# A change to a kernel

A Trainium2 kernel in Tile. Each change is traced through the code before it is run; then its result is given, and at the end why.

## The inputs

From the reference program:

~~~python
D_MODEL = 2048
BATCH = 1
SEQ = 256
DEPTH = 2
HEAD_DIM = 128
MIX_WIDTH = 2048
Q_BLOCK = 128
ROPE_THETA = 10000.0
EPS = 1e-6
MASKED = -1e30
FORCED = 1e9
NSA_HEADS = 8
NSA_KV_GROUPS = 2
NSA_CMP_LEN = 32
NSA_CMP_STRIDE = 16
NSA_CMP_HIDDEN = 256
NSA_SEL_LEN = 64
NSA_SEL_TOPN = 16
NSA_WINDOW = 512
DIFF_HEADS = 4
DIFF_QK_DIM = 64
DIFF_V_DIM = 128
DSA_HEADS = 12
DSA_KV_HEADS = 4
IDX_HEADS = 16
IDX_DIM = 64
DSA_TOPK_MAX = 256
MEM_HEADS = 4
MEM_LEN = 256
EVEN_SPLITS = (
    NSA_HEADS * HEAD_DIM,
    6 * NSA_KV_GROUPS * HEAD_DIM,
    NSA_HEADS * 3,
    NSA_HEADS * HEAD_DIM,
    DIFF_HEADS * 2 * DIFF_QK_DIM,
    DIFF_HEADS * 2 * DIFF_QK_DIM,
    DIFF_HEADS * DIFF_V_DIM,
    DIFF_HEADS * DIFF_V_DIM,
    MEM_HEADS * HEAD_DIM,
    MEM_HEADS * HEAD_DIM,
)
EVEN_IN = sum(EVEN_SPLITS)
ODD_IN = sum(ODD_SPLITS)
DEPTH_2 = 1
POOL_WIDTH = 1024
POOL_WINDOWS = (2, 4, 8, 16)
POOL_GROUPS = len(POOL_WINDOWS)
POOL_GROUP = POOL_WIDTH // POOL_GROUPS
def setup_inputs(seed=0):
    out = dict(first_inputs(seed))
    for name, value in second_inputs(seed + 1).items():
        if name != "x":
            out[name + "_2"] = value
    return out
def setup_inputs(seed=0):
    import zlib
    import numpy as np
    out = dict(_drawn_inputs(seed))
    spreads = {}
    factors = {'norm_gain': 3.049,
     'mem_norm_gain': 8.0,
     'mem_qk_gain': 8.0,
     'nsa_qk_gain': 8.0,
     'diff_qk_gain': 5.539,
     'diff_lambda': 7.103,
     'diff_subln_gain': 6.381,
     'dsa_qk_gain': 8.0,
     'g_mix_2': 4.806,
     'g_cross_2': 8.0,
     'g_mem_2': 8.0,
     'g_ffn_2': 64.0,
     'g_final_2': 7.839}
    for name, (base, spread) in spreads.items():
        noise = np.random.default_rng([zlib.crc32(name.encode()), seed]).standard_normal(out[name].shape)
        drawn = base * np.exp(spread * noise) if base else spread * noise
        out[name] = __import__('jax').numpy.asarray(drawn.astype(out[name].dtype))
    for name, factor in factors.items():
        out[name] = (out[name] * factor).astype(out[name].dtype)
    return out
~~~

## The kernel

This version passes the check below. Parts that the changes do not touch are left out, as marked.

~~~python
from collections import deque
from contextlib import ExitStack
import numpy as np
import concourse.bass as bass
import concourse.tile as tile
from concourse import mybir
from concourse._compat import with_exitstack
F32 = mybir.dt.float32
F32R = mybir.dt.float32r
BF = mybir.dt.bfloat16
I32 = mybir.dt.int32
U32 = mybir.dt.uint32
AF = mybir.ActivationFunctionType
OP = mybir.AluOpType
AX = mybir.AxisListType
PSUM = bass.MemoryType.PSUM
# ... lines 17 to 24 left out
def _const_layout():
    items = [("ident", 128), ("cos128", 256), ("sin128", 256), ("cos64", 128), ("sin64", 128),
             ("cmpc", 128), ("cmps", 128), ("cmpmask", 30), ("causal", 128), ("inv", 16), ("fold", 30),
# ... lines 28 to 34 left out
def _constants():
# ... lines 36 to 42 left out
    for dim, nm in ((128, "128"), (64, "64")):
        half = dim // 2
        e = -np.arange(half, dtype=np.float32) / np.float32(half)
        inv = (10000.0 ** e.astype(np.float64)).astype(np.float32)
        ang = (np.arange(256, dtype=np.float32)[:, None] * inv[None, :]).astype(np.float64)
# ... lines 48 to 51 left out
        if dim == 128:
            last = (np.arange(15) * 16 + 31).astype(np.float32)
            ang = (last[:, None] * inv[None, :]).astype(np.float64)
# ... lines 55 to 71 left out
    inv = (500000.0 ** e.astype(np.float64)).astype(np.float32)
    put("inv", np.broadcast_to(inv, (128, 16)))
# ... lines 74 to 86 left out
class Flow:
# ... lines 88 to 92 left out
    def add(self, gen):
        p = Piece(gen)
        self.side.append(p)
        return p
    def pump(self, n=None):
        ready = []
        for p in self.side:
            if p.ready():
                ready.append(p)
# ... lines 102 to 113 left out
    def need(self, *pieces):
        while not all(p.done for p in pieces):
            assert self.pump(), "side work waits for work that is not there"
        return pieces[0].value if len(pieces) == 1 else [p.value for p in pieces]
@with_exitstack
def stack_kernel(ctx: ExitStack, tc: tile.TileContext, io):
# ... lines 120 to 122 left out
    sp = ctx.enter_context(tc.tile_pool(name="sp", bufs=4))
    hp = ctx.enter_context(tc.tile_pool(name="hp", bufs=8))
    W = {"pool": ctx.enter_context(tc.tile_pool(name="wp", bufs=1)), "raw": 4, "hi": 2, "lo": 2}
    lay = ctx.enter_context(ExitStack())
    lc = lay.enter_context(tc.tile_pool(name="lc", bufs=1))
    gp = lc.tile([128, 7, KT], F32, name="gp")
    nc.sync.dma_start(gp, io["gains_p"])
# ... lines 130 to 134 left out
    identb = lc.tile([128, 128], BF, name="identb")
    causb = lc.tile([128, 128], BF, name="causb")
# ... lines 137 to 142 left out
    def load_consts():
        nc.sync.dma_start(ident, io["consts"][:, :128])
        nc.sync.dma_start(mg, io["mem_gain_p"])
        nc.sync.dma_start(cst, io["consts"][:, 128:C_OFF["dmul"][0]])
# ... lines 147 to 151 left out
    def mm(out, lhsT, rhs, start, stop):
        nc.tensor.matmul(out, lhsT=lhsT, rhs=rhs, start=start, stop=stop, skip_group_check=True)
    def raw_block(src, pool=None):
        n = src.shape[1]
        if pool is None:
            raw = W["pool"].tile([128, 1024], F32, name="wr", bufs=W["raw"])[:, :n]
# ... lines 158 to 161 left out
    def split_block(src, lo_eng=None, pool=None, into=None):
        n = src.shape[1]
        raw = raw_block(src, pool)
        hi = into[0] if into else W["pool"].tile([128, 1024], F32R, name="wh", bufs=W["hi"])[:, :n]
        nc.scalar.activation(hi, raw, AF.Copy)
        lo = into[1] if into else W["pool"].tile([128, 1024], F32R, name="wl", bufs=W["lo"])[:, :n]
        (lo_eng or nc.vector).tensor_tensor(lo, raw, hi.bitcast(F32), op=OP.subtract)
# ... lines 169 to 180 left out
    def split_T(t, src, gain):
        if gain is None:
            nc.scalar.activation(t[:, 0, :], src, AF.Copy)
            nc.vector.tensor_tensor(t[:, 1, :], src, t[:, 0, :].bitcast(F32), op=OP.subtract)
        else:
            nc.scalar.activation(t[:, 0, :], src, AF.Copy, scale=gain)
# ... lines 187 to 197 left out
    class Acts:
# ... lines 199 to 203 left out
        def new(self):
            if len(self.T) % 2 == 0:
                self.two = self.pair()
            self.T.append(self.two[:, len(self.T) % 2])
# ... lines 208 to 210 left out
    def chunk_in(A, row, bank):
        c = len(A.T) // 4
        for kk in range(2):
            pt = bank(4)
            for j in range(2):
                for tb in range(2):
                    w = (2 * kk + j) * 128
                    nc.tensor.transpose(pt[:, 2 * j + tb, :], row[tb][:, w:w + 128], ident)
# ... lines 219 to 221 left out
        for tb in range(2):
            junk = sp.tile([128, 512], BF, name="junk", bufs=1)
            nc.scalar.activation(junk, row[tb], AF.Square, accum_out=A.ss[:, tb, c:c + 1])
# ... lines 225 to 228 left out
    def proj_N(blks, T, psum, order=None):
        P = [psum.tile([128, 512], F32, name="pp") for _ in range(2)]
# ... lines 231 to 246 left out
    def proj_T(blks, T, psum, bc, dst):
        out = []
        for u in range(2):
            P = [psum.tile([128, 512], F32, name="pp") for _ in range(2)]
# ... lines 251 to 263 left out
            for c in range(2):
                nc.scalar.activation(o[:, c, :], P[c][:, 256:], AF.Copy)
                nc.vector.tensor_tensor(o[:, c, :], o[:, c, :], P[c][:, :256], op=OP.add)
            nc.gpsimd.tensor_tensor(o, o, bc[:, None, :].to_broadcast([128, 2, 256]), op=OP.mult)
            out.append(o)
        return out
    def proj_small(src, n, hT, bank):
        hi, lo = [], []
        per = 1024 // n
        P = bank()[:n, :256]
        k = 0
        while k < KT:
# ... lines 276 to 284 left out
    def blocks(name, c):
        a = io[name]
        return [a[c, b] for b in range(a.shape[1])]
    def warm_up(bank):
        wa = lc.tile([128, 512], BF, name="wa")
        nc.vector.memset(wa, 0.0)
        wb = lc.tile([128, 1], F32, name="wb")
        nc.scalar.activation(wb, ones, AF.Copy)
        ps = bank()
        for _ in range(12):
            mm(ps, wa[:, :128], wa, True, True)
    with lay:
        W["yp"] = lay.enter_context(tc.tile_pool(name="yp", bufs=5))
# ... lines 298 to 303 left out
        main = {"raw", "dv", "zr", "th", "xc", "xT", "vs", "vw", "kTs", "kTw", "rows", "rawT"}
# ... lines 305 to 312 left out
        def evac_N(P, rstd, name="raw"):
            out = []
            for tb in range(2):
                r = t2(name)
                nc.scalar.activation(r, P[tb], AF.Copy, scale=rstd[:, tb:tb + 1])
                out.append(r)
            return out
        def head_rms(raw, nh, dim):
            ss = lc.tile([128, 8], F32, name="hss", bufs=4)
            for h in range(nh):
                junk = sp.tile([128, 512], BF, name="junk", bufs=1)
# ... lines 324 to 345 left out
        def transpose4(dst, src, nt, scale=None):
# ... lines 347 to 349 left out
            if scale is None:
                nc.scalar.activation(dst, pt[:, :nt, :], AF.Copy)
            else:
                nc.scalar.activation(dst, pt[:, :nt, :], AF.Copy, scale=scale)
        def softmax_rows(S, n, W, sc, mult=None):
# ... lines 355 to 357 left out
            if isinstance(sc, float):
# ... lines 359 to 363 left out
            for j in range(n):
                s = sc if isinstance(sc, float) else sc[:, j:j + 1]
                if mult is None:
                    nc.scalar.activation(p[:, j, :W], S[:, j, :W], AF.Exp, bias=nb[:, j:j + 1], scale=s,
                                         accum_out=l[:, j:j + 1])
                else:
                    nc.scalar.activation(p[:, j, :W], S[:, j, :W], AF.Exp, bias=nb[:, j:j + 1], scale=s)
# ... lines 371 to 378 left out
        def prob_T(pT, p, n, nsb, tb):
# ... lines 380 to 383 left out
            nc.scalar.activation(pT[:, :n, :nsb, tb * 128:(tb + 1) * 128],
                                 pt[:, :n * nsb, :].rearrange("p (j s) t -> p j s t", j=n), AF.Copy)
        def g_attn_head(qs, ks, sc, masks, causal, mult=None):
            pT = t4("pT").rearrange("p (j s t) -> p j s t", j=2, s=2)
            for tb in range(2):
                W = 128 * (tb + 1) if causal else 256
# ... lines 390 to 413 left out
        def z_in(blks, A):
            out = []
            for z in proj_T(blks, A.T, pp, A.bc, lambda u: t2p("zr")):
                th = t2p("th")
                nc.scalar.activation(th, z, AF.Tanh, scale=0.5)
                nc.vector.scalar_tensor_tensor(th, th, 1.0, z, op0=OP.add, op1=OP.mult)
                out.append(th)
# ... lines 421 to 444 left out
        def out_proj(name, Y, src, dst, nxt):
            for c in range(4):
                row = []
                for tb in range(2):
                    t = t2("xc")
                    nc.sync.dma_start(t, src[:, tb, c * 512:(c + 1) * 512])
                    row.append(t)
                P = proj_N(blocks(name, c), Y, pp, Y.order)
                for tb in range(2):
                    nc.vector.tensor_tensor(row[tb], row[tb], P[tb], op=OP.add)
                    nc.sync.dma_start(dst[:, tb, c * 512:(c + 1) * 512], row[tb])
                chunk_in(nxt, row, bank)
        def g_prep(raw, dst, nh, dim, cg=None, sg=None, q_scale=None, rows_scale=False, scale=None, nt=4, rot=None):
            for tb in range(2):
# ... lines 459 to 475 left out
                transpose4(dst[:, :, tb * 128:(tb + 1) * 128], src, nt, scale=scale)
# ... lines 477 to 479 left out
        def mem_kv(layer, A, src=None):
            P = proj_N(blocks("w_mem", 2 * layer), src or A.T, pp)
            if src:
                src.scale()
            raw = evac_N(P, A.rstd)
            kT = heads4("mkT")
            pk = fl.add(g_prep(raw, kT, 4, 128, rows_scale=True, scale=mgain[:, layer:layer + 1]))
            P = proj_N(blocks("w_mem", 2 * layer + 1), A.T, pp)
            v = t4("mv").rearrange("p (s c) -> p s c", s=2)
            for tb in range(2):
                nc.scalar.activation(v[:, tb, :], P[tb], AF.Copy, scale=A.rstd[:, tb:tb + 1])
            return kT, v, pk
        def mem_q(blks, A, mem):
# ... lines 493 to 498 left out
            kT, v, pk = mem
            def pair(hh):
                hs = (2 * hh, 2 * hh + 1)
                yield [pq, pk]
# ... lines 503 to 507 left out
        class FromT:
# ... lines 509 to 512 left out
            def load(self):
                if self.n < 8:
# ... lines 515 to 517 left out
                    self.xs.append(t)
                    self.n += 1
            def __getitem__(self, k):
                while len(self.A.T) <= k:
# ... lines 522 to 535 left out
            def scale(self):
# ... lines 537 to 545 left out
        def layer0(la, xdst, nxt):
            M, X = Acts(MG), Acts(NG)
            mem0 = mem_kv(0, M, FromT(M, io["memT"], load_consts))
            xt = FromT(X, io["xT"])
            pe = la.tile([128, 2, 32], F32, name="pe")
            nc.sync.dma_start(pe, io["cmp_pe"])
            w2 = la.tile([128, 2, 2, 128], F32, name="w2")
            nc.sync.dma_start(w2, io["cmp_w2"])
            rows = t2("rows")
            nc.sync.dma_start(rows, io["rows"][:, :512].to_broadcast([128, 512]))
            rows2 = t2("rows")
            nc.sync.dma_start(rows2, io["rows"][:, 512:1024].to_broadcast([128, 512]))
            xt.scale()
# ... lines 559 to 565 left out
            for nm, o in (("s", 256), ("w", 384), ("q", 0)):
                cg = la.tile([128, 2, 128], F32, name="cg" + nm)
                sg = la.tile([128, 2, 128], F32, name="sg" + nm)
                gain_tables(cg, sg, c128, s128, rows[:, R_NSA + o:R_NSA + o + 128], 2, 128)
# ... lines 570 to 572 left out
            gain_tables(cgc, sgc, con("cmpc", 15)[:, None, :], con("cmps", 15)[:, None, :],
                        rows[:, R_NSA + 128:R_NSA + 256], 1, 128)
# ... lines 575 to 582 left out
            for i in range(2):
                junk = sp.tile([128, 512], BF, name="junk", bufs=1)
# ... lines 585 to 594 left out
            for kv, rawT in enumerate(proj_T(W_(2), X.T, pp, X.bc, lambda u: t2p("rawT"))):
# ... lines 596 to 603 left out
                blk.append(b)
            kcT = la.tile([128, 2, 15], F32, name="kcT")
            vc = la.tile([15, 2, 128], F32, name="vc")
            def compress(kv):
                ph = bank()[:, :256]
                for i in range(8):
                    w = raw_block(io["cmp_w1"][kv, i])
# ... lines 611 to 613 left out
                    for _ in range(3):
                        yield
                part = t2("cpart")[:, :256]
                nc.scalar.activation(part, ph, AF.Copy)
# ... lines 618 to 623 left out
                nc.scalar.activation(hz, pt[:, :2, :30], AF.Copy)
                nc.scalar.activation(th, hz, AF.Tanh, scale=0.5)
# ... lines 626 to 639 left out
                for g in range(2):
                    junk = sp.tile([128, 512], BF, name="junk", bufs=1)
# ... lines 642 to 654 left out
            def kv_sw(c, nm):
                P = proj_N(W_(c), X.T, pp)
                kT[nm], vv[nm] = t2p("kT" + nm), t2p("v" + nm)
                raw = [t2("raw") for _ in range(2)]
                for tb in range(2):
                    nc.scalar.activation(raw[tb][:, :256], P[tb][:, :256], AF.Copy, scale=rstd[:, tb:tb + 1])
                    nc.scalar.activation(vv[nm][:, tb, :], P[tb][:, 256:], AF.Copy, scale=rstd[:, tb:tb + 1])
# ... lines 662 to 681 left out
            def g_diff(tb):
                yield dP
                W = 128 * (tb + 1)
                t = slice(tb * 128, (tb + 1) * 128)
                o = t2("don").rearrange("p (h d) -> p h d", h=4)
                for hp2 in range(2):
                    ps, rls = [], []
                    for j in range(2):
# ... lines 690 to 696 left out
                        ps.append(p)
                        rls.append(rl)
# ... lines 699 to 711 left out
                    nc.scalar.activation(aT[:, :n, :], pt[:, :n, :], AF.Copy)
# ... lines 713 to 727 left out
            def g_gates(Pg):
# ... lines 729 to 731 left out
                for tb in range(2):
# ... lines 733 to 735 left out
                    nc.scalar.activation(zg, pt[:, 0, :24], AF.Copy, scale=rstd[:, tb:tb + 1])
                    nc.scalar.activation(zg, zg, AF.Tanh, scale=0.5)
# ... lines 738 to 762 left out
            def g_nsa_head(h, wait):
# ... lines 764 to 766 left out
                for tb in range(2):
                    W = 128 * (tb + 1)
# ... lines 769 to 783 left out
            def g_nsa_out(h0, pc, heads):
                yield [pc]
# ... lines 786 to 790 left out
                nc.scalar.activation(pcT, pt[:15].rearrange("p (h b) t -> p h (b t)", h=2), AF.Copy)
# ... lines 792 to 805 left out
            def g_zb(zb, on):
                ys = []
                for tb in range(2):
                    th = t2("qro")
                    nc.scalar.activation(th, zb[tb], AF.Tanh, scale=0.5)
# ... lines 811 to 814 left out
                    ys.append(th)
# ... lines 816 to 835 left out
            gP = fl.add(g_gates(proj_small(io["w_ag"], 24, X.T, bank)))
            nsa_q(1)
            pc = fl.add(g_cprob(cP + qP + [gP]))
            nos = []
            for h0 in range(0, 8, 2):
                hd = [fl.add(g_nsa_head(h, [kP["s"], kP["w"], gP, qP[h // 4]])) for h in (h0, h0 + 1)]
                nos.append(fl.add(g_nsa_out(h0, pc, hd)))
# ... lines 843 to 851 left out
            out_proj("w_out0", Y, io["x"], xdst, nxt)
            return mem1
        def layer1(la, X, mem1, xsrc, xdst, nxt):
            rstd, rbc = X.rstd, X.bc
            rows = t2("rows")
            nc.sync.dma_start(rows[:, :256], io["rows"][:, R_DSA:R_DSA + 256].to_broadcast([128, 256]))
# ... lines 858 to 862 left out
            for o in (0, 128):
                cg = la.tile([128, 2, 128], F32, name=f"cg{o}")
                sg = la.tile([128, 2, 128], F32, name=f"sg{o}")
                gain_tables(cg, sg, c128, s128, rows[:, o:o + 128], 2, 128)
                tabs.append((cg, sg))
# ... lines 868 to 870 left out
            def index_q(c):
                raw = evac_N(proj_N(W_(c), X.T, pp), rstd)
                iqT.append(heads4("iqT"))
                iP.append(fl.add(g_prep(raw, iqT[c], 8, 64, c64, s64)))
# ... lines 875 to 877 left out
            def g_index_k(Pg):
                nc.vector.tensor_copy(ikT, Pg)
                yield
                for tb in range(2):
# ... lines 882 to 885 left out
                    nc.scalar.activation(ik, pt[:, 0, :80], AF.Copy, scale=rstd[:, tb:tb + 1])
# ... lines 887 to 897 left out
            iP.append(fl.add(g_index_k(proj_small(io["w_ik"], 80, X.T, bank))))
            index_q(1)
            selb = la.tile([128, 2, 256], BF, name="selb")
            def g_index(tb):
                yield iP
                t = slice(tb * 128, (tb + 1) * 128)
                W = 128 * (tb + 1)
                acc = la.tile([128, 256], F32, name="acc", bufs=2)
                for hh in range(8):
                    Ss = []
                    for j in range(2):
# ... lines 909 to 911 left out
                        Ss.append(S)
# ... lines 913 to 966 left out
        def mixer(ap2, X, xsrc, xdst, X2, nxt):
            rstd = X.rstd
            posi = lc.tile([128, 2], I32, name="posi", bufs=1)
            nc.sync.dma_start(posi, io["pos"])
            posf = lc.tile([128, 2], F32, name="posf", bufs=1)
            nc.vector.tensor_copy(posf, posi)
            ang = lc.tile([128, 2, 16], F32, name="ang", bufs=1)
            for tb in range(2):
                nc.vector.tensor_scalar(ang[:, tb, :], con("inv"), posf[:, tb:tb + 1], None, op0=OP.mult)
            cs = ap2.tile([128, 2, 2, 16], F32, name="cs")
            for f, shift in ((0, 0.25), (1, 0.0)):
# ... lines 978 to 985 left out
                if f == 0:
                    nc.vector.tensor_scalar(rr, rr, float(np.float32(np.pi / 2)), None, op0=OP.add)
# ... lines 988 to 991 left out
            nc.sync.dma_start(dmul, io["consts"][:, o:o + 512].rearrange("p (t s) -> p t s", t=2))
            dmask = ap2.tile([128, 2, 256], BF, name="dmask")
            nc.vector.tensor_scalar(dmask, dmul, 0.0, NEG, op0=OP.is_equal, op1=OP.mult)
            psc = ap2.tile([128, 8], F32, name="psc")
            nc.sync.dma_start(psc, io["pool_scale"])
            Y = Mixed(4, 5, 6, 7, 0, 1, 2, 3)
            def part_rope(raw, tb):
# ... lines 999 to 1001 left out
                cb = cs[:, tb, 0, None, :].to_broadcast([128, 4, 16])
                sb = cs[:, tb, 1, None, :].to_broadcast([128, 4, 16])
                for u in range(2):
                    nc.vector.tensor_tensor(a[:, :, 16 * u:16 * u + 16], r3[:, :, 16 * u:16 * u + 16], cb, op=OP.mult)
# ... lines 1006 to 1036 left out
            def pool_in(c):
                pv = evac_N(proj_N(W_(c), X.T, pp), rstd, "dv")
                return pv, raw_block(io["w_pool"][c])
            def g_pool(g, pv, wpl):
                bm = t2p("bm")
                o = C_OFF["pool"][0] + g * 512
                nc.sync.dma_start(bm, io["consts"][:, o:o + 512].rearrange("p (s t) -> p s t", s=2))
# ... lines 1044 to 1051 left out
                nc.scalar.activation(mx, ps, AF.Copy)
# ... lines 1053 to 1072 left out
            ckT = ap2.tile([128, 4, 256], F32, name="ckT")
            cv = ap2.tile([128, 2, 512], F32, name="cv")
            cqT = ap2.tile([128, 4, 256], F32, name="cqT")
            M2 = Acts(GMEM, lambda: t4("mhT").bitcast(F32R).rearrange("p (k a t) -> p k a t", k=2, a=2))
            FromT(M2, io["mem2T"]).scale()
            proj_T(blocks("w_cross", 0), M2.T, pp, M2.bc, lambda u: ckT[:, 2 * u:2 * u + 2, :])
            proj_T(blocks("w_cross", 2), X2.T, pp, X2.bc, lambda u: cqT[:, 2 * u:2 * u + 2, :])
            Y = Mixed(0, 1)
            def g_cross(hh):
                hs = (2 * hh, 2 * hh + 1)
                pT = yield from g_attn_head([cqT[:, h, :] for h in hs], [ckT[:, h, :] for h in hs],
                                            lambda tb: SCALE, None, False)
                yield [cvP]
                o = yield from g_attn_out(
                    pT, [(lambda sb, h=h: cv[:, sb, h * 128:(h + 1) * 128]) for h in hs], False)
                yield
                for j in range(2):
                    Y.put(2 * hh + j, o[:, j, :])
            cvP = Piece(None)
            for hh in range(2):
                Y.add([2 * hh, 2 * hh + 1], g_cross(hh))
            P = proj_N(blocks("w_cross", 1), M2.T, pp)
            for tb in range(2):
                nc.scalar.activation(cv[:, tb, :], P[tb], AF.Copy, scale=M2.rstd[:, tb:tb + 1])
            cvP.done = True
            out_proj("w_co", Y, xdst, xsrc, nxt)
        warm_up(bank)
        xd0, xd1 = io["xd0"], io["xd1"]
        X1, XM, XC, XP = Acts(NGM0), Acts(GMIX), Acts(GCROSS), Acts(GFFN, lambda: new_pair(hp))
        with tc.tile_pool(name="ap0", bufs=1) as ap0:
            mem1 = layer0(ap0, xd0, X1)
        with tc.tile_pool(name="ap1", bufs=1) as ap1:
            layer1(ap1, X1, mem1, xd0, xd1, XM)
        with tc.tile_pool(name="ap2", bufs=1) as ap2:
            mixer(ap2, XM, xd1, xd0, XC, XP)
        hT, rbc = XP.T, XP.bc
    peer(nc, tc, io, xd1, hT, rbc, hp, sp, W, ident, mm, split_block, proj_T, blocks, power_rstd, new_pair)
ND = 4
NC = 128 - ND
FIRST = (0, 76)
SECOND = (26, 103)
def peer(nc, tc, io, xd, hT, rbc, hp, sp, W, ident, mm, split_block, proj_T, blocks, power_rstd, new_pair):
    cd = io["cd"]
    with ExitStack() as es:
# ... lines 1117 to 1128 stand in the diff
        nc.sync.dma_start(iota, io["consts"][:, o:o + 128])
        sk = carve(256).rearrange("p (a k) -> p a k", a=2)
        nc.sync.dma_start(sk, io["sub_keys"])
        eT = pk.tile([128, 2, 256], F32, name="eT")
        gP = pk.tile([128, 3, 256], F32, name="gP")
        iob = pk.tile([128, 128], BF, name="iob")
        ust = pk.tile([128, 128], BF, name="ust")
        oneb = pk.tile([128, 1], BF, name="oneb")
        row = pk.tile([128, 1], F32, name="row")
        posi = pk.tile([128, NC], I32, name="posi")
        more = pk.tile([1, 4], F32, name="more")
        flag = pk.tile([1, 1], I32, name="flag")
        nc.vector.tensor_copy(iob, iota)
        junk = carve(128)
        nc.vector.scalar_tensor_tensor(junk, ident, 1.0, iota, op0=OP.mult, op1=OP.mult, accum_out=row)
        nc.vector.tensor_scalar(ust, iota, row, None, op0=OP.is_gt)
        nc.gpsimd.memset(oneb, 1.0)
        with ExitStack() as pu_stack:
            pu = pu_stack.enter_context(tc.tile_pool(name="pu", bufs=4, space=PSUM))
            pq = pu_stack.enter_context(tc.tile_pool(name="pq", bufs=3, space=PSUM))
            pc = pu_stack.enter_context(tc.tile_pool(name="pc", bufs=1, space=PSUM))
            qT = []
            for c in range(4):
                for q in proj_T(blocks("w_pq", c), hT, pu, rbc,
                                lambda u: carve(512).rearrange("p (j t) -> p j t", j=2)):
                    qT += [q[:, 0, :], q[:, 1, :]]
            stiles = [carve(512).rearrange("p (h k) -> p h k", h=4) for _ in range(4)]
            s2 = [carve(128) for _ in range(2)]
            cands = [carve(256) for _ in range(4)]
            v12 = [[carve(128).rearrange("p (h k) -> p h k", h=8) for _ in range(2)] for _ in range(2)]
            i12 = [[carve(128).rearrange("p (h k) -> p h k", h=8) for _ in range(2)] for _ in range(2)]
            f12 = [[carve(128).rearrange("p (h k) -> p h k", h=8) for _ in range(2)] for _ in range(2)]
            scv = [carve(128).rearrange("p (h k) -> p h k", h=8) for _ in range(2)]
            sci = [carve(128).rearrange("p (h k) -> p h k", h=8) for _ in range(2)]
            c12 = [[carve(128).rearrange("p (h k) -> p h k", h=8) for _ in range(2)] for _ in range(2)]
            e12 = [[carve(128).rearrange("p (h k) -> p h k", h=8) for _ in range(3)] for _ in range(2)]
            oh = [carve(1024).rearrange("p (h k i) -> p h k i", h=4, k=16) for _ in range(2)]
            gt = [carve(16) for _ in range(2)]
            gb = [carve(128).bitcast(BF).rearrange("p (a k) -> p a k", a=2) for _ in range(2)]
            gr = [carve(128) for _ in range(2)]
            def top16(v, i, src, tmp):
                iu = i.bitcast(U32)
                nc.vector.max(out=v[:, 0:8], in_=src)
                nc.vector.max_index(out=iu[:, 0:8], in_max=v[:, 0:8], in_values=src)
                nc.vector.match_replace(out=tmp, in_to_replace=v[:, 0:8], in_values=src, imm_value=-3e38)
                yield
                nc.vector.max(out=v[:, 8:16], in_=tmp)
                nc.vector.max_index(out=iu[:, 8:16], in_max=v[:, 8:16], in_values=tmp)
                yield
            def topk_steps():
                n = 0
                for tb in range(2):
                    t = slice(tb * 128, (tb + 1) * 128)
                    for hg in range(2):
                        st = []
                        for a in range(2):
                            ps = pq.tile([128, 4, 128], F32, name="pq")
# ... lines 1186 to 1188 left out
                            nc.scalar.activation(s, ps, AF.Copy)
                            st.append(s)
# ... lines 1191 to 1201 left out
                    e1, e2, gate = e12[tb]
                    nc.vector.tensor_scalar(e1.bitcast(U32), sci[tb].bitcast(U32), 4, None, op0=OP.logical_shift_right)
                    nc.vector.tensor_scalar(e2.bitcast(U32), sci[tb].bitcast(U32), 15, None, op0=OP.bitwise_and)
# ... lines 1205 to 1209 left out
                    for a in range(2):
                        for hg in range(2):
                            hs = slice(4 * hg, 4 * hg + 4)
                            w = oh[hg]
                            nc.vector.tensor_tensor(w, c12[tb][a][:, hs, :, None].to_broadcast([128, 4, 16, 16]), io16,
                                                    op=OP.is_equal)
# ... lines 1216 to 1224 left out
                    nc.vector.reciprocal(den[:, 8:], den[:, :8])
                    nc.vector.tensor_tensor(gate, gate, den[:, 8:, None].to_broadcast([128, 8, 16]), op=OP.mult)
                    pt = pq.tile([128, 4, 128], F32, name="pq")
                    for a in range(3):
                        nc.tensor.transpose(pt[:, a, :], e12[tb][a].rearrange("p h k -> p (h k)"), ident)
                    nc.vector.tensor_copy(eT[:, :, t], pt[:, :2, :])
                    g0, r = gb[tb], gr[tb]
                    nc.vector.tensor_copy(g0[:, 0, :], pt[:, 2, :])
                    nc.vector.tensor_copy(gP[:, 0, t], g0[:, 0, :])
                    nc.vector.tensor_tensor(r, pt[:, 2, :], gP[:, 0, t], op=OP.subtract)
                    yield
                    nc.vector.tensor_copy(g0[:, 1, :], r)
                    nc.vector.tensor_copy(gP[:, 1, t], g0[:, 1, :])
                    nc.vector.tensor_tensor(gP[:, 2, t], r, gP[:, 1, t], op=OP.subtract)
                    yield
            def u_block(e2, nt, pool_lo, pool_end=True):
                end = nc.gpsimd if pool_end else nc.vector
                P = pu.tile([128, 512], F32, name="pp")
                for b in range(2):
                    hi, lo = split_block(io["w_u"][e2, b], nc.gpsimd if pool_lo and b else None)
                    for j in range(8):
                        k = 8 * b + j
                        mm(P, hi[:, j * 128:(j + 1) * 128], hT[k].rearrange("p s t -> p (s t)"), k == 0, False)
                    for j in range(8):
                        k = 8 * b + j
                        mm(P[:, :256], lo[:, j * 128:(j + 1) * 128], hT[k][:, 0, :], False, k == KT - 1)
                a = pk.tile([128, 256], F32, name="ua", bufs=2)
                nc.scalar.activation(a, P[:, 256:], AF.Copy)
                nc.vector.tensor_tensor(a, a, P[:, :256], op=OP.add)
                end.tensor_tensor(a, a, rbc, op=OP.mult)
                if nt < 256:
                    nc.scalar.activation(C[:, e2, nt:256], a[:, nt:], AF.Gelu_apprx_tanh)
                if nt:
                    nc.scalar.activation(a[:, :nt], a[:, :nt], AF.Gelu_apprx_tanh)
                    end.tensor_tensor(C[:, e2, :nt], C[:, e2, :nt], a[:, :nt], op=OP.mult)
            steps = topk_steps()
            n0 = 0
            per = 5
            done = False
            while not done:
                u_block(n0, 0, True)
                n0 += 1
                for _ in range(per):
                    if next(steps, "end") == "end":
# ... lines 1269 to 1276 stand in the diff
                for u in range(4):
                    t = 4 * q4 + u
                    w = pk.tile([128, 4, 128], BF, name="oh", bufs=3)
                    nc.vector.tensor_scalar(w[:, 0, :], iob, eT[:, 0, t:t + 1], None, op0=OP.is_equal)
                    for a in range(3):
                        nc.vector.tensor_scalar(w[:, 1 + a, :], iob, eT[:, 1, t:t + 1], gP[:, a, t:t + 1],
                                                op0=OP.is_equal, op1=OP.mult)
                    for a in range(3):
                        mm(ps[:, u, :], w[:, 0, :], w[:, 1 + a, :], u == 0 and a == 0, u == 3 and a == 2)
                    mm(cnt[:, t // 128, :], w[:, 0, :], w[:, 1, :], t == 0, t == 255)
                t4 = slice(4 * q4, 4 * q4 + 4)
                v = ps.rearrange("p t e -> p e t")
                nc.vector.tensor_tensor(C[:, :n, t4], C[:, :n, t4], v[:, :n], op=OP.mult)
                if n < 128:
                    nc.scalar.activation(C[:, n:, t4], v[:, n:], AF.Copy)
            def places():
                tmp = W["pool"].tile([128, 1024], F32, name="wr", bufs=W["raw"])
                M = tmp[:, :256].bitcast(BF).rearrange("p (c e) -> p c e", c=4)
                T = tmp[:, 256:512].bitcast(BF).rearrange("p (c e) -> p c e", c=4)
                X = tmp[:, 512:1024].rearrange("p (c e) -> p c e", c=4)
                e = slice(0, NC)
                nc.vector.tensor_scalar(X[:, :2, e], cnt[:, :, e], 0.0, None, op0=OP.is_gt)
                nc.vector.tensor_tensor(M[:, 1, e], X[:, 0, e], X[:, 1, e], op=OP.mult)
                nc.vector.tensor_tensor(M[:, 0, e], X[:, 0, e], M[:, 1, e], op=OP.subtract)
                nc.vector.tensor_tensor(M[:, 2, e], X[:, 1, e], M[:, 1, e], op=OP.subtract)
                nc.vector.tensor_tensor(X[:, 2, e], X[:, 0, e], M[:, 2, e], op=OP.add)
                nc.vector.tensor_scalar(M[:, 3, e], X[:, 2, e], -1.0, 1.0, op0=OP.mult, op1=OP.add)
                pt = pq.tile([128, 4, 128], F32, name="pq")
                for c in range(4):
                    mm(pt[:NC, 0, c:c + 1], M[:, c, e], oneb, c == 0, c == 3)
                nc.vector.tensor_copy(T[:NC], pt[:NC, 0, :4, None].to_broadcast([NC, 4, 128]))
                ps = pq.tile([128, 4, 128], F32, name="pq")
                for c in range(4):
                    mm(ps[:, c, e], ust, M[:, c, e], c == 0, False)
                    for d in range(c):
                        mm(ps[:, c, e], T[:NC, d, :], oneb[:NC].to_broadcast([NC, NC]), False, False)
                    mm(ps[:, c, e], T[:NC, c, :], ust[:NC, e], False, c == 3)
                nc.vector.tensor_tensor(X[:, :, e], M[:, :, e], ps[:, :, e], op=OP.mult)
# ... lines 1315 to 1332 stand in the diff
                while q4 < 64 and q4 * (q_end - n0) < 64 * (e2 + 1 - n0):
# ... lines 1334 to 1346 stand in the diff
        for d in (2, 3, 0, 1):
            for tb in range(2):
                py[tb][d] = py_pool.tile([128, 512], F32, name=f"py{tb}{d}")
        def halves(dst, src):
            nc.scalar.activation(dst[:, 0, :], src, AF.Copy)
            nc.vector.tensor_tensor(dst[:, 1, :], src, dst[:, 0, :].bitcast(F32), op=OP.subtract)
        def product(c2, b, hi, lo, tbs, first=False, off=0):
            for tb in tbs:
                t = slice(tb * 128 - off, (tb + 1) * 128 - off)
                for j in range(2):
                    o = py[tb][2 * b + j]
                    w = slice(j * 512, (j + 1) * 512)
                    mm(o, c2[:, 0, t], hi[:, w], first, False)
                    mm(o, c2[:, 1, t], hi[:, w], False, False)
            for tb in tbs:
                t = slice(tb * 128 - off, (tb + 1) * 128 - off)
                for j in range(2):
                    mm(py[tb][2 * b + j], c2[:, 0, t], lo[:, j * 512:(j + 1) * 512], False, False)
        turn = [0, 0]
        def split_half(v, b, into=None):
            src = v[:, b * 1024:(b + 1) * 1024]
            i = turn[0]
            turn[0] += into is None
            hi = into[0] if into else hp.tile([128, 1024], F32R, name="hT")
            nc.scalar.activation(hi, src, AF.Copy)
            if into:
                lo = into[1]
            elif i % 3 < 2:
                lo = W["pool"].tile([128, 1024], F32R, name="wr", bufs=W["raw"])
            else:
                lo = W["pool"].tile([128, 1024], F32R, name="wl", bufs=W["lo"])
            nc.vector.tensor_tensor(lo, src, hi.bitcast(F32), op=OP.subtract)
            return hi, lo
        def c_place():
            i = turn[1] % 4
            turn[1] += 1
            if i < 2:
                return pk.tile([128, 2, 256], F32R, name="c2", tag=("eT", "gP")[i])
            if i == 2:
                two.append(hp.tile([128, 2, 2, 256], F32R, name="hT"))
            return two[-1][:, i % 2]
        two = []
        more_reg = nc.values_load(flag[0:1, 0:1], min_val=0, max_val=1)
        for i, e2 in enumerate(range(NC, 128)):
            c2 = c_place()
            halves(c2, C[:, e2, :256])
            for b in range(2):
                hi, lo = split_block(io["w_v"][e2 * 128:(e2 + 1) * 128, b * 1024:(b + 1) * 1024])
                product(c2, b, hi, lo, (0, 1), first=i == 0)
        c_stack.close()
# ... lines 1397 to 1406 stand in the diff
            else:
                off = 128 * tbs[0]
                halves(c2[:, :, :128], c[:, off:off + 128])
            return c2, v, off
        def packed(j, tbs):
            c2, v, off = fetch(j, tbs)
            for b in range(2):
                hi, lo = split_half(v, b)
                product(c2, b, hi, lo, tbs, off=off)
            return v
        def halves_of(j):
            return tuple(tb for tb, (a, z) in enumerate((FIRST, SECOND)) if a <= j < z)
        one = [j for j in range(NC) if len(halves_of(j)) == 1]
        both = [j for j in range(NC) if len(halves_of(j)) == 2]
        last_js, both = both[-2:], both[:-2]
        order, both = both[:4], both[4:]
        late = [xd[:, 0, :], xd[:, 1, :], io["g_final"].to_broadcast([128, D])]
        while one or both:
            if one and len(one) >= len(both):
                order.append(one.pop(0))
            else:
                order.append(both.pop(0))
        xg = [vp.tile([128, D], F32, name=f"xg{i}") for i in range(3)]
        for i, j in enumerate(order):
            v = packed(j, halves_of(j))
            if i >= len(order) - 12 and i % 2 == 0 and late:
                k = 3 - len(late)
                nc.gpsimd.tensor_copy(xg[k][:, :1], v[:, :1])
                nc.sync.dma_start(xg[k], late.pop(0))
        last = []
        for i, j in enumerate(last_js):
            c2, v, _ = fetch(j, (0, 1), vp.tile([128, 2, 256], F32R, name="lc", bufs=2))
            last.append((c2, [split_half(v, b, [vp.tile([128, 1024], F32R, name="lw", bufs=8) for _ in range(2)])
                              for b in range(2)]))
        with tc.If(more_reg, preferred_fallthrough_block=False):
            for r in range(NC):
                tbs = tuple(tb for tb in range(2) if tb not in halves_of(r))
                if tbs:
                    packed(r, tbs)
        g = xg[2].rearrange("p (c n) -> p c n", c=4)
        rs = []
        for tb in range(2):
            t = slice(tb * 128, (tb + 1) * 128)
            y = xg[tb].rearrange("p (c n) -> p c n", c=4)
            ss = sp.tile([128, 2, 4], F32, name="xss", bufs=5)[:, 0, :]
            for c in range(4):
                for i, (c2, ws) in enumerate(last):
                    hi, lo = ws[c // 2]
# ... lines 1455 to 1459 left out
                junk = sp.tile([128, 512], BF, name="junk", bufs=1)
# ... lines 1461 to 1465 left out
            rs.append(sp.tile([128, 2], F32, name="rstd", bufs=3)[:, :1])
            power_rstd(rs[tb], tot, 1.0 / D)
        for tb in range(2):
            y = xg[tb].rearrange("p (c n) -> p c n", c=4)
            for c in (0, 2):
                nc.scalar.activation(y[:, c, :], y[:, c, :], AF.Copy, scale=rs[tb])
                nc.vector.scalar_tensor_tensor(y[:, c + 1, :], y[:, c + 1, :], rs[tb], g[:, c + 1, :],
                                               op0=OP.mult, op1=OP.mult)
                nc.sync.dma_start(io["out"][:, tb, c * 512:(c + 2) * 512], xg[tb][:, c * 512:(c + 2) * 512])
def _two_pi():
    out, rest = [], 2.0 * np.pi
    for _ in range(3):
        m, e = np.frexp(rest)
        c = float(np.ldexp(np.floor(np.ldexp(m, 9)), int(e) - 9))
        out.append(c)
        rest -= c
    out.append(float(np.float32(rest)))
# ... lines 1483 to 1489 left out
def _prep(inp):
    a = {}
    def rows(v):
        return np.ascontiguousarray(v.reshape(2, 128, D).transpose(1, 0, 2))
    def pk(v):
# ... lines 1495 to 1497 left out
    a["x"] = rows(inp["x"][0])
    a["xT"] = colsT(inp["x"][0])
    a["memT"] = colsT(inp["mem"][0])
    a["mem2T"] = colsT(inp["mem_2"][0])
    a["consts"] = _constants()
    a["gains_p"] = np.stack([pk(inp["norm_gain"][0]), pk(inp["norm_gain"][1]), pk(inp["mem_norm_gain"]),
                             pk(inp["g_mix_2"][0]), pk(inp["g_cross_2"][0]), pk(inp["g_mem_2"][0]),
                             pk(inp["g_ffn_2"][0])], 1)
    a["mem_gain_p"] = np.ascontiguousarray(inp["mem_qk_gain"].reshape(4, 128).T)
    a["rows"] = np.concatenate([inp["nsa_qk_gain"][0].ravel(), inp["diff_qk_gain"][0].ravel(),
                                inp["diff_subln_gain"][0].ravel(), inp["diff_lambda"][0].ravel(),
                                inp["dsa_qk_gain"][0].ravel()])[None]
    wm = inp["mem_w_kv"]
    a["w_mem"] = np.concatenate([_blocks(wm[0], (0, 512)), _blocks(wm[1], (0, 512))])
    a["w_cross"] = np.concatenate([_blocks(inp["w_ck_2"][0], (0,), (0,)), _blocks(inp["w_cv_2"][0], (0,)),
                                   _blocks(inp["w_cq_2"][0], (0,), (0,))])
    we = inp["even_w_in"][0]
    a["w_even"] = _blocks(we, (1536, 2048, 1024, 0, 512, 5656, 3608, 4120, 4632, 2584, 3096, 5144, 6168), (2, 9, 10, 12))
    a["w_ag"] = np.ascontiguousarray(we[:, 2560:2584].reshape(KT, 128, 24).transpose(1, 0, 2)).reshape(128, KT * 24)
    a["w_out0"] = _blocks(inp["w_out"][0], (0, 512, 1024, 1536))
    a["cmp_w1"] = np.ascontiguousarray(
        inp["nsa_cmp_w1"][0].reshape(2, 8, 4, 128, 256).transpose(0, 1, 3, 2, 4)).reshape(2, 8, 128, 1024)
    a["cmp_w2"] = np.ascontiguousarray(inp["nsa_cmp_w2"][0].reshape(2, 2, 128, 128).transpose(2, 0, 1, 3))
    a["cmp_pe"] = np.ascontiguousarray(inp["nsa_cmp_pos"][0].transpose(2, 0, 1))
    wo = inp["odd_w_in"][0]
    a["w_odd"] = _blocks(wo, (2560, 3072, 1536, 2048, 0, 512, 1024, 3664, 4176, 4688, 5200, 5712), (7, 8, 9, 11))
    a["w_ik"] = np.ascontiguousarray(wo[:, 3584:3664].reshape(KT, 128, 80).transpose(1, 0, 2)).reshape(128, KT * 80)
    a["w_out1"] = _blocks(inp["w_out"][1], (0, 512, 1024, 1536))
    a["w_in2"] = _blocks(inp["w_in_2"][0], range(0, 4096, 512))
    a["w_pool"] = np.ascontiguousarray(
        inp["w_pool_2"][0].reshape(2, 2, 2, 128, 256).transpose(0, 3, 1, 2, 4)).reshape(2, 128, 1024)
    a["pool_scale"] = np.ascontiguousarray(inp["pool_scale_2"][0].reshape(8, 128).T)
    a["pos"] = np.ascontiguousarray(inp["positions_2"][0].reshape(2, 128).T)
    a["w_out2"] = _blocks(inp["w_out_2"][0], (0, 512, 1024, 1536))
    a["w_co"] = _blocks(inp["w_co_2"][0], (0, 512, 1024, 1536))
    a["w_pq"] = _blocks(inp["w_pq_2"][0], (0, 512, 1024, 1536), range(4))
    a["sub_keys"] = np.ascontiguousarray(np.stack([inp["sub_keys_1_2"][0].T, inp["sub_keys_2_2"][0].T], 1))
    a["w_u"] = np.ascontiguousarray(
        inp["w_u_2"][0].reshape(128, 128, 2, 8, 128).transpose(1, 2, 4, 3, 0)).reshape(128, 2, 128, 1024)
    a["w_v"] = inp["w_v_2"][0].reshape(128, 128, D).transpose(1, 0, 2).reshape(128 * 128, D)
    a["g_final"] = inp["g_final_2"][None]
    return {k: np.ascontiguousarray(v) for k, v in a.items()}
def build(arrays):
    import concourse.bacc as bacc
    nc = bacc.Bacc("TRN2", target_bir_lowering=False, num_devices=1)
    io = {k: nc.dram_tensor(k, v.shape, mybir.dt.from_np(v.dtype), kind="ExternalInput").ap()
# ... lines 1544 to 1550 stand in the diff
    return nc
def kernel(**inputs):
    from concourse.bass_utils import run_bass_kernel_spmd
    arrays = _prep({k: np.asarray(v) for k, v in inputs.items()})
    nc = build(arrays)
    r = run_bass_kernel_spmd(nc, [arrays], core_ids=[0])
    return r.results[0]["out_0_dram"].transpose(1, 0, 2).reshape(1, 256, D)
~~~

## The check

Each version is built for the chip and then run in the instruction-level simulator with its race detector on. The run must end, and the outputs must be finite and agree with the reference within bounds. A version can fail by a data race, a semaphore race, a deadlock, NaN or inf, wrong values, a read of memory that it has not written, or a refusal by the build. The simulator fills memory that was never written with NaN and refuses most reads of bytes that still belong to an earlier tile. Tile gives a tile its slot at its first write; tiles of one tag take their slots in the order in which the code first writes them, while other ready work may be reordered; a deadlock over slots is found when the kernel is built.

## Change 1, to the kernel above

~~~diff
--- before.py
+++ after.py
@@ -1117,12 +1117,12 @@
         pk = es.enter_context(tc.tile_pool(name="pk", bufs=1, reuse_waits="tile"))
         c_stack = es.enter_context(ExitStack())
         cpool = c_stack.enter_context(tc.tile_pool(name="Cp", bufs=1, reuse_waits="tile"))
-        C = cpool.tile([128, 128, 257], F32, name="C")
+        C = cpool.tile([128, 128, 256], F32, name="C")
         scr = C[:, 64:, :].rearrange("p a b -> p (a b)")
         pos = [0]
         def carve(n):
             pos[0] += n
-            assert pos[0] <= 64 * 257
+            assert pos[0] <= 64 * 256
             return scr[:, pos[0] - n:pos[0]]
         iota = carve(128)
         o = C_OFF["iota128"][0]
@@ -1269,8 +1269,6 @@
                         done = True
                         break
             assert n0 <= 64
-            nc.vector.tensor_scalar(C[:, :, 256:257].bitcast(I32).rearrange("p a o -> p (a o)"), iob, 128.0, row,
-                                    op0=OP.mult, op1=OP.add)
             cnt = pc.tile([128, 2, 128], F32, name="cnt")
             def g_quad(q4, n):
                 ps = pq.tile([128, 4, 128], F32, name="pq")
@@ -1315,18 +1313,35 @@
                 at = tmp[:, 256:256 + NC]
                 nc.vector.tensor_reduce(at, X[:, :, e].rearrange("p c e -> p e c"), axis=AX.X, op=OP.add)
                 nc.vector.tensor_copy(posi, at)
+                nc.vector.tensor_scalar(X[:, 0, e].bitcast(I32), posi, 127, None, op0=OP.bitwise_and)
+                nc.vector.tensor_scalar(X[:, 1, e].bitcast(I32), posi, 7, None, op0=OP.logical_shift_right)
+                nc.vector.tensor_copy(pmd[0], X[:, 0:2, e].bitcast(I32))
                 nc.vector.tensor_scalar(more[:, 0:1], ps[:1, 1, 0:1], -1.0, 128.0 * SECOND[0], op0=OP.mult, op1=OP.add)
                 nc.vector.tensor_scalar(more[:, 1:2], ps[:1, 2, 0:1], -128.0 * FIRST[1], None, op0=OP.add)
                 nc.vector.tensor_scalar(more[:, 2:3], ps[:1, 3, 0:1], -128.0 * SECOND[1], None, op0=OP.add)
                 nc.vector.tensor_reduce(more[:, 3:4], more[:, 0:3], axis=AX.X, op=OP.max)
                 nc.vector.tensor_scalar(flag, more[:, 3:4], 0.0, None, op0=OP.is_gt)
-            sent = [0]
-            def send(e2):
-                i = nc.gpsimd.indirect_dma_start(cd, bass.IndirectOffsetOnAxis(posi[:, e2:e2 + 1], 0), C[:, e2, :],
-                                                 None).ins
-                tc.declare_no_dep(i, group="rows", reason="every row has a place of its own")
-                tc.add_to_no_dep_group("rows", i)
+            sent, pmd = [0, 0], []
+            def send(n):
+                i = nc.sync.dma_start(cd[512 * n:512 * (n + 1), :].rearrange("(a p) t -> p a t", p=128),
+                                      C[:, 4 * n:4 * n + 4, :]).ins
                 sent[0] += 1
+            def invert(n):
+                ws = []
+                for e2 in range(4 * n, 4 * n + 4):
+                    w = pk.tile([128, 4, 128], BF, name="oh", bufs=3)
+                    nc.vector.tensor_scalar(w[:, 0, :NC], iob[:, :NC], pmd[0][:, 1, e2:e2 + 1], None, op0=OP.is_equal)
+                    nc.scalar.activation(w[:, 1, :NC], w[:, 0, :NC], AF.Copy, scale=row)
+                    nc.scalar.activation(w[:, 2, :NC], w[:, 0, :NC], AF.Copy, scale=float(e2))
+                    nc.vector.tensor_scalar(w[:, 3, :], iob, pmd[0][:, 0, e2:e2 + 1], None, op0=OP.is_equal)
+                    mm(inv[:, :, :NC], w[:, 3, :], w[:, 1:3, :NC], e2 == 0, e2 == NC - 1)
+                sent[1] += 1
+                if sent[1] == NC // 4:
+                    tmp = W["pool"].tile([128, 1024], F32, name="wr", bufs=W["raw"])
+                    nc.scalar.activation(tmp[:, :NC], inv[:, 0, :NC], AF.Copy)
+                    nc.vector.scalar_tensor_tensor(tmp[:, :NC], inv[:, 1, :NC], 128.0, tmp[:, :NC],
+                                                   op0=OP.mult, op1=OP.add)
+                    nc.vector.tensor_copy(posi, tmp[:, :NC])
             q4, q_end = 0, 98
             for e2 in range(n0, 128):
                 u_block(e2, 4 * q4, False, q4 < 64)
@@ -1334,13 +1349,18 @@
                     g_quad(q4, e2 + 1)
                     q4 += 1
                     if q4 == 64:
+                        pmd.append(pk.tile([128, 2, NC], F32, name="pmd", tag="eT"))
                         places()
+                        inv = pc.tile([128, 2, 128], F32, name="inv", tag="cnt")
                 if q4 == 64:
-                    for _ in range(6):
-                        if sent[0] < min(e2, NC):
+                    for _ in range(2):
+                        if 4 * sent[0] + 4 <= min(e2, NC):
                             send(sent[0])
-            while sent[0] < NC:
+                        if sent[1] < NC // 4:
+                            invert(sent[1])
+            while sent[0] < NC // 4:
                 send(sent[0])
+            assert sent[1] == NC // 4
             assert q4 == 64
         py_pool = es.enter_context(tc.tile_pool(name="py", bufs=1, space=PSUM, reuse_waits="tile"))
         py = [[None] * 4 for _ in range(2)]
@@ -1397,10 +1417,11 @@
         vp = es.enter_context(tc.tile_pool(name="vp", bufs=1, reuse_waits="tile"))
         wide = io["w_v"]
         def fetch(j, tbs, into=None):
-            c = vp.tile([128, 257], F32, name="cb", bufs=8)
-            nc.sync.dma_start(c, cd[j * 128:(j + 1) * 128, :])
+            c = vp.tile([128, 256], F32, name="cb", bufs=8)
+            at = bass.IndirectOffsetOnAxis(posi[:, j:j + 1], 0)
+            nc.gpsimd.indirect_dma_start(c, None, cd, at)
             v = vp.tile([128, 2048], F32, name="vb", bufs=7)
-            nc.gpsimd.indirect_dma_start(v, None, wide, bass.IndirectOffsetOnAxis(c[:, 256:257].bitcast(I32), 0))
+            nc.gpsimd.indirect_dma_start(v, None, wide, at)
             c2, off = into or c_place(), 0
             if len(tbs) == 2:
                 halves(c2, c[:, :256])
@@ -1544,7 +1565,7 @@
           for k, v in arrays.items()}
     for nm in ("xd0", "xd1"):
         io[nm] = nc.dram_tensor(nm, (128, 2, D), F32, kind="Internal").ap()
-    io["cd"] = nc.dram_tensor("cd", (128 * NC, 257), F32, kind="Internal").ap()
+    io["cd"] = nc.dram_tensor("cd", (128 * NC, 256), F32, kind="Internal").ap()
     io["out"] = nc.dram_tensor("out_0_dram", (128, 2, D), F32, kind="ExternalOutput").ap()
     with tile.TileContext(nc, schedule_with_timeline_sim=True) as tc:
         stack_kernel(tc, io)
~~~

### Trace

1. The hunks in order.
- `C` and the carve limit go from 257 to 256 columns.
- The write of `C[:, :, 256:257]` is removed.
- `places()` gains two integer ops on `posi` into `X[:, 0:2, e]` and a copy into `pmd[0]`.
- `send` becomes a plain store on `nc.sync` of four blocks; its no-dep group goes.
- New `invert` uses tag `oh` (3 slots), PSUM `inv`, a `wr` tile, and rewrites `posi`.
- The loop creates `pmd` on tag `eT` and `inv` on tag `cnt`, with two sends and two inverts per trip.
- `fetch` gathers `c` from `cd` and `v` from `w_v`, both by `posi[:, j:j+1]`; `cb` has 256 columns.
- `cd` has 256 columns.

2. Does the smaller scratch hold the carves? Printed ones: iota 128, sk 256, junk 128, qT 8*512 = 4096, stiles 2048, s2 256, cands 1024, v12/i12/f12 1536, scv and sci 512, c12 512, e12 768, oh 2048, gt 32, gb 256, gr 256. The sum is 13856, against 64*256 = 16384. It fits with 2528 to spare. SBUF use falls by 512 bytes per partition for `C` and 32 for each `cb` slot; `pmd` (992 bytes) lies within the 2048 of `eT`.

3. Is column 256 still read anywhere? `fetch` no longer uses `c[:, 256:257]`; `u_block` writes up to 256, `g_quad` uses `t4` up to 255, and the tail uses `C[:, e2, :256]`. Nothing reads the removed column. `iob` and `row` are still written before their new readers.

4. The new ops in `places()`. `nc.vector.tensor_copy(posi, at)` makes integer places. `bitwise_and` 127 and `logical_shift_right` 7 read int32 and write int32 views of `X`. The Trainium skill's page on DVE scalar operands says that bitwise and logical shifts pass raw bits exactly, with a raw immediate. Is `X` still needed at that point? Its last reader is the reduction into `at`, at floats 256 to 379 of `tmp`; `X` starts at 512, so the bytes are disjoint and the overwrite follows the reduction. The copy to F32 turns values below 128 into exact floats. Both `X` rows were written over the same `e` range that is copied.

5. `pmd` on tag `eT`, one slot. The last readers of `eT` are the quads; `pmd` is created when `q4 == 64`, after the last `g_quad`, so its first write waits for that release. Later `c_place` takes `eT` with `c2`, first written after all inverts in code order. No cycle: `pmd` readers are DVE ops that need only `oh` slots, freed by matmuls into `inv`.

6. `inv` on tag `cnt`, one slot in `pc`. `cnt` is last read by the first op of `places()`, before the first `invert` matmul. Size 2*128*4 = 1024 bytes, one bank. Can another start clear its bits? Other matmuls write `pu` and `pq` tiles, whose banks differ. `e2 == 0` starts the group and 123 ends it; 248 columns fit the bank. Only `[:, :, :NC]` is written and only that is read.

7. `invert` by hand. For source partition p and block e2, `w[:, 0]` is one at column place>>7, and `w[:, 3]` is one at place&127. Row 1 holds p times the mark, row 2 e2 times the mark; both at most 127, exact in bf16. The product gives `inv[m, 0, c]` = p and `inv[m, 1, c]` = e2 for place c*128+m. All of `w[:, 1:3, :NC]` and `w[:, 3, :]` is written before the matmul. Trip n=0 covers e2 0 to 3, n=15 covers 60 to 63, n=30 covers 120 to 123. Finally `posi[m, c]` = 128*e2 + p, at most 15871.
Each place is taken once, since the four classes are numbered by prefix counts, so each entry has one contributor. `scalar_tensor_tensor` has one PSUM input, `inv[:, 1]`, and one SBUF input; legal. The ACT copy with `scale=row` uses a `[128,1]` pointer scale, a form `evac_N` also has.

8. Does `cd` match this index? `send(n)` stores `cd[512n + a*128 + p]` from `C[p, 4n+a]`, which is row 128*e2 + p. `w_v` is laid out by `transpose(1, 0, 2)` with the same row, and the old column was `iob*128 + row`, the same number. Column j of `posi` holds places 128j to 128j+127, as the old contiguous load of `cd` did, so `halves_of(j)` still applies.

9. Loop counts. With `q_end` 98, `q4` is 64 at e2=97 at the latest: `63*(98-n0) < 64*(98-n0)`. From 97 to 127 are 31 trips, two inverts each, so 31 inverts end by e2=112 and the assert holds. Sends at e2=97: n=0 and 1, blocks 0 to 7, complete. At e2=112 the limit is 28 (4*27+4 = 112); at e2=124 it is 31. The last send reads blocks 120 to 123, whose `u_block` has run. Every block below e2+1 has all quads applied at that point.

10. Could the gather outrun the stores? The store now sits on the sync queue and the gather on gpsimd. The Trainium skill's DMA page says a read of DMA-written bytes needs the first DMA's completion semaphore. The gather names the whole of `cd` as its source, each store names its rows, and Tile tracks accesses on the tensor; the removed no-dep group covered only writes against writes. The stores lie in disjoint rows. So the first gather waits for all 31 stores.

11. Could `posi` be read in its old meaning? The rewrite is the last op of the last `invert`, after the integer reads; the gathers come later in code and depend on it as an offset operand. The `posi` tile is in `pk`, which stays open and whose tag nobody else takes.

12. Slots in the tail: `cb` 8 and `vb` 7, both first written by gpsimd in the order of `fetch`, and `halves` and `split_half` read them in the same order. `C` is released only after the sync stores have read it. No hold-and-wait appears, in the `If` block included.

13. Weighing. No fault was followed to a failure. The riskiest new access is the gather `nc.gpsimd.indirect_dma_start(c, None, cd, at)`, closed by its naming all of `cd` after the stores, and by the inverted `posi`, which stays within 15871. Remaining doubt is over builder acceptance of the int32 bit ops and of the indirect source tracking. The forecast is a pass.

Verdict before the run: it passes the check (chance of passing: 83 in 100).

### Result

The version passed the check.

## Why change 1 passed

A near version was refused by the build:

~~~text
ValueError: Not enough space for pool "Cp" with 128 kb per partition, max_allocated=0 in MemoryType.SB. There was 127.84375 kb per partition left
  Pool allocated at kernel.py:1119
  line 1576, in kernel: nc = build(arrays)
  line 1571, in build: stack_kernel(tc, io)
~~~

From that version to this one:

~~~diff
--- before.py
+++ after.py
@@ -1137,5 +1137,4 @@
         row = pk.tile([128, 1], F32, name="row")
         posi = pk.tile([128, NC], I32, name="posi")
-        pmd = pk.tile([128, 2, NC], F32, name="pmd")
         more = pk.tile([1, 4], F32, name="more")
         flag = pk.tile([1, 1], I32, name="flag")
@@ -1317,5 +1316,5 @@
                 nc.vector.tensor_scalar(X[:, 0, e].bitcast(I32), posi, 127, None, op0=OP.bitwise_and)
                 nc.vector.tensor_scalar(X[:, 1, e].bitcast(I32), posi, 7, None, op0=OP.logical_shift_right)
-                nc.vector.tensor_copy(pmd, X[:, 0:2, e].bitcast(I32))
+                nc.vector.tensor_copy(pmd[0], X[:, 0:2, e].bitcast(I32))
                 nc.vector.tensor_scalar(more[:, 0:1], ps[:1, 1, 0:1], -1.0, 128.0 * SECOND[0], op0=OP.mult, op1=OP.add)
                 nc.vector.tensor_scalar(more[:, 1:2], ps[:1, 2, 0:1], -128.0 * FIRST[1], None, op0=OP.add)
@@ -1323,5 +1322,5 @@
                 nc.vector.tensor_reduce(more[:, 3:4], more[:, 0:3], axis=AX.X, op=OP.max)
                 nc.vector.tensor_scalar(flag, more[:, 3:4], 0.0, None, op0=OP.is_gt)
-            sent = [0, 0]
+            sent, pmd = [0, 0], []
             def send(n):
                 i = nc.sync.dma_start(cd[512 * n:512 * (n + 1), :].rearrange("(a p) t -> p a t", p=128),
@@ -1332,8 +1331,8 @@
                 for e2 in range(4 * n, 4 * n + 4):
                     w = pk.tile([128, 4, 128], BF, name="oh", bufs=3)
-                    nc.vector.tensor_scalar(w[:, 0, :NC], iob[:, :NC], pmd[:, 1, e2:e2 + 1], None, op0=OP.is_equal)
+                    nc.vector.tensor_scalar(w[:, 0, :NC], iob[:, :NC], pmd[0][:, 1, e2:e2 + 1], None, op0=OP.is_equal)
                     nc.scalar.activation(w[:, 1, :NC], w[:, 0, :NC], AF.Copy, scale=row)
                     nc.scalar.activation(w[:, 2, :NC], w[:, 0, :NC], AF.Copy, scale=float(e2))
-                    nc.vector.tensor_scalar(w[:, 3, :], iob, pmd[:, 0, e2:e2 + 1], None, op0=OP.is_equal)
+                    nc.vector.tensor_scalar(w[:, 3, :], iob, pmd[0][:, 0, e2:e2 + 1], None, op0=OP.is_equal)
                     mm(inv[:, :, :NC], w[:, 3, :], w[:, 1:3, :NC], e2 == 0, e2 == NC - 1)
                 sent[1] += 1
@@ -1351,4 +1350,5 @@
                     q4 += 1
                     if q4 == 64:
+                        pmd.append(pk.tile([128, 2, NC], F32, name="pmd", tag="eT"))
                         places()
                         inv = pc.tile([128, 2, 128], F32, name="inv", tag="cnt")
~~~

The place where it could most easily have broken is space. The per-block coordinates `pmd` need 2 × 124 × 4 = 992 bytes per partition. The near version gave them a tile of their own in `pk`, `pmd = pk.tile([128, 2, NC], F32, name="pmd")`. The build then stopped at `Cp`: 128 kb wanted (128 × 256 × 4 = 131072 bytes), 127.84375 kb left (130912 bytes), so 160 bytes short.

This version creates it with `pk.tile([128, 2, NC], F32, name="pmd", tag="eT")`. Tiles of one tag share slots sized to the largest, and `eT` is 2 × 256 × 4 = 2048 bytes, so `pmd` costs nothing more. Giving back 992 bytes covers the 160 missing. The rule is the message's: a pool must fit in what is left per partition.

Sharing is safe because `pmd` is created at `q4 == 64`, after the last `g_quad` has read `eT`, and before `places()` writes it; `c2` takes the tag later, after the inverts.

The values hold as well: `send(n)` puts `C[p, e2]` at row 128·e2 + p, and the inverted `posi` yields that same number for both gathers. The likely guard between stores and gathers is Tile's dependency tracking on `cd`; the pass agrees with it in the simulator, and the chip is not run.

The trace in hindsight. Step 2 decided it: "`pmd` (992 bytes) lies within the 2048 of `eT`" is the fact the near version lacked, though the trace did not show how thin the margin was. Step 5 closed the slot's reuse, and the counts of steps 2, 7 and 9 recount correctly: printed carves 13856 of 16384, `posi` up to 15871, and 31 inverts done by e2=112 at the latest.

Step 2 summed only the printed carves; a carve in a left-out line would add to that sum, and the assert in `carve` guards the limit when the kernel is built. Step 10 rested partly on how Tile tracks an indirect source, which no printed line states. The result settles, for the builder and simulator, the open doubt on the int32 bit operations.

To carry over. When a change adds a persistent tile to a pool opened before a very large one, add its bytes against what the large pool leaves, and check whether it shares a dead tile's tag.
